# A change to a kernel

A Trainium2 kernel in Tile. Each change is traced through the code before it is run; then its result is given, and at the end why.

## The inputs

From the reference program:

~~~python
D_MODEL = 1024
BATCH = 1
SEQ = 256
DEPTH = 2
HEAD_DIM = 64
GDN_WIDTH = 3 * D_MODEL // 8
CONV_WIDTH = D_MODEL // 4
FOX_WIDTH = D_MODEL - GDN_WIDTH - CONV_WIDTH
MIX_WIDTH = GDN_WIDTH + CONV_WIDTH + FOX_WIDTH
GDN_HEADS = GDN_WIDTH // HEAD_DIM
FOX_HEADS = FOX_WIDTH // HEAD_DIM
GDN_SHORT_CONV = 4
GDN_CHUNK = 64
CONV_KERNEL = 31
FOX_BLOCK = 128
FFN_DENSE = ((8 * D_MODEL // 3 + 127) // 128) * 128
N_EXPERTS = 8
TOP_K = 2
FFN_EXPERT = 7 * D_MODEL // 2
MOE_BLOCK = 128
N_DENSE = (DEPTH + 1) // 2
N_MOE = DEPTH // 2
DEEPNORM_ALPHA = (2 * DEPTH) ** 0.25
DEEPNORM_BETA = (8 * DEPTH) ** -0.25
LN_EPS = 1e-5
NORM_EPS = 1e-6
IN_SIZES = (GDN_WIDTH, GDN_WIDTH, GDN_WIDTH, GDN_HEADS, GDN_HEADS, GDN_WIDTH,
            2 * CONV_WIDTH,
            FOX_WIDTH, FOX_WIDTH, FOX_WIDTH, FOX_HEADS)
IN_COLS = sum(IN_SIZES)
kernel_name = 'hybrid_gdn_conformer_fox_moe_deepnorm'
~~~

The reference program's inputs, by name, type and shape:

~~~text
x: float32 [1, 256, 1024]
w_in: float32 [2, 1024, 3218]
mix_scale: float32 [2, 1024]
w_out: float32 [2, 1024, 1024]
gdn_conv_w: float32 [2, 4, 1152]
gdn_a_log: float32 [2, 6]
gdn_dt_bias: float32 [2, 6]
gdn_norm_w: float32 [2, 64]
cnv_dw_w: float32 [2, 31, 256]
cnv_dw_b: float32 [2, 256]
cnv_ln_g: float32 [2, 256]
cnv_ln_b: float32 [2, 256]
fox_f_bias: float32 [2, 6]
ln_mix_g: float32 [2, 1024]
ln_mix_b: float32 [2, 1024]
ln_ffn_g: float32 [2, 1024]
ln_ffn_b: float32 [2, 1024]
ffn_w1: float32 [1, 1024, 2816]
ffn_w3: float32 [1, 1024, 2816]
ffn_w2: float32 [1, 2816, 1024]
moe_router: float32 [1, 1024, 8]
moe_w1: float32 [1, 8, 1024, 3584]
moe_w3: float32 [1, 8, 1024, 3584]
moe_w2: float32 [1, 8, 3584, 1024]
~~~

## The kernel

This version passes the check below. Parts that the changes do not touch are left out, as marked.

~~~python
from contextlib import ExitStack, nullcontext
import concourse.bass as bass
import concourse.tile as tile
from concourse import mybir
from concourse._compat import with_exitstack
F32 = mybir.dt.float32
F32R = mybir.dt.float32r
I32 = mybir.dt.int32
AF = mybir.ActivationFunctionType
OP = mybir.AluOpType
AX = mybir.AxisListType
PSUM = bass.MemoryType.PSUM
D = 1024
SEQ = 256
NB = 2
HD = 64
H = 6
# ... lines 18 to 23 stand in the diff
ORDER = 'TQVGFKkRCab'
TURNS = [None] + [0] * 21
FFN_DENSE = 2816
FFN_EXPERT = 3584
NE = 8
ALPHA = 4.0 ** 0.25
LN_EPS = 1e-5
NORM_EPS = 1e-6
BIG = 1.0e30
C_Q, C_K, C_V, C_DEC, C_GATE, C_GLU = 0, 384, 768, 1152, 1164, 1548
C_FQ, C_FK, C_FV = 2060, 2444, 2828
R_C4, R_C31, R_CB, R_LG, R_LB, R_MS, R_NW, R_ROWS = 0, 36, 98, 100, 102, 104, 112, 113
@with_exitstack
def tile_hybrid_decoder(ctx: ExitStack, tc: tile.TileContext, x_in, w_in, mix_scale, w_out, gdn_conv_w,
                        gdn_a_log, gdn_dt_bias, gdn_norm_w, cnv_dw_w, cnv_dw_b, cnv_ln_g, cnv_ln_b,
                        fox_f_bias, ln_mix_g, ln_mix_b, ln_ffn_g, ln_ffn_b, ffn_w1, ffn_w3, ffn_w2,
                        moe_router, moe_w1, moe_w3, moe_w2, out, stop=None):
    nc = tc.nc
    V, S, G, T = nc.vector, nc.scalar, nc.gpsimd, nc.tensor
    cst = ctx.enter_context(tc.tile_pool(name="cst", bufs=1))
    wp = {"more": None, "n": 0,
          "base": ctx.enter_context(tc.tile_pool(name="wgt", bufs=1, side="right", reuse_waits="tile"))}
    WB = (3, 2, 2)
    def more_weights(name):
        stack = ctx.enter_context(ExitStack())
        wp["more"] = stack.enter_context(tc.tile_pool(name=name, bufs=1, side="right", reuse_waits="tile"))
        wp["stack"] = stack
    def fewer_weights():
        wp["stack"].close()
        wp["more"] = None
    iot = cst.tile([128, 128], F32, name="iot")
    G.iota(iot, pattern=[[1, 128]], base=0, channel_multiplier=-1, allow_small_or_imprecise_dtypes=True)
    ident = cst.tile([128, 128], F32, name="ident")
    V.tensor_scalar(ident, iot, 0.0, None, op0=OP.is_equal)
    upper = cst.tile([128, 128], F32, name="upper")
    V.tensor_scalar(upper, iot, 0.0, None, op0=OP.is_ge)
    supper = cst.tile([128, 128], F32, name="supper")
    V.tensor_scalar(supper, iot, 0.0, None, op0=OP.is_gt)
    ones = cst.tile([128, 128], F32, name="ones")
    V.memset(ones, 1.0)
    bd = cst.tile([128, 128], F32, name="bd")
    V.memset(bd, 0.0)
    V.memset(bd[:64, :64], 1.0)
    V.memset(bd[64:, 64:], 1.0)
    ubd = cst.tile([128, 128], F32, name="ubd")
    V.tensor_mul(ubd, upper, bd)
    tmp_stack = ctx.enter_context(ExitStack())
    tmp = tmp_stack.enter_context(tc.tile_pool(name="tmp", bufs=1, side="right"))
    jp = tmp.tile([128, 64], F32, name="jp")
    up64 = cst.tile([128, 64], F32, name="up64")
    id64 = cst.tile([128, 64], F32, name="id64")
    msk_dt = cst.tile([128, 64], F32, name="msk_dt")
    for p in range(2):
        V.tensor_copy(jp[64 * p:64 * p + 64], iot[64 * p:64 * p + 64, 64 * p:64 * p + 64])
    V.tensor_scalar(up64, jp, 0.0, None, op0=OP.is_ge)
    V.tensor_scalar(id64, jp, 0.0, None, op0=OP.is_equal)
    V.tensor_scalar(msk_dt, up64, 2.0 * BIG, -BIG, op0=OP.mult, op1=OP.add)
    ci = tmp.tile([128, 64], I32, name="ci")
    ri = tmp.tile([128, 64], I32, name="ri")
    G.iota(ci, pattern=[[1, 64]], base=0, channel_multiplier=0)
    G.iota(ri, pattern=[[0, 64]], base=0, channel_multiplier=1)
    V.tensor_scalar(ri, ri, 63, None, op0=OP.bitwise_and)
    V.tensor_tensor(ri, ri, ci, op=OP.bitwise_xor)
    xr = tmp.tile([128, 64], F32, name="xr")
    V.tensor_copy(xr, ri)
    xlo_ = tmp.tile([128, 64], F32, name="xlo_")
    V.tensor_scalar(xlo_, jp, 0.0, None, op0=OP.is_lt)
    V.tensor_mul(xlo_, xlo_, xr)
    lvl = []
    for k in range(6):
        m = cst.tile([128, 64], F32, name=f"lvl{k}")
        V.tensor_scalar(m, xlo_, float(2 ** (k + 1)), None, op0=OP.is_lt)
        V.scalar_tensor_tensor(m, xlo_, float(2 ** k), m, op0=OP.is_ge, op1=OP.mult)
        lvl.append(m)
    lvl0t = cst.tile([128, 64], F32, name="lvl0t")
    V.tensor_scalar(lvl0t, jp, 0.0, None, op0=OP.is_gt)
    V.tensor_mul(lvl0t, lvl0t, xr)
    V.tensor_scalar(lvl0t, lvl0t, 1.0, None, op0=OP.is_equal)
    tmp_stack.close()
    fmask = cst.tile([128, 384], F32, name="fmask")
    V.tensor_scalar(fmask[:, 0:128], iot, 0.0, BIG, op0=OP.is_gt, op1=OP.mult)
    V.memset(fmask[:, 128:256], 0.0)
    V.tensor_copy(fmask[:, 256:384], fmask[:, 0:128])
    mhalf = cst.tile([128, 16], F32, name="mhalf")
    V.memset(mhalf, -0.5)
    xt = cst.tile([128, NB, D], F32, name="xt")
    for b in range(NB):
        nc.sync.dma_start(xt[:, b, :], x_in[0, b * 128:(b + 1) * 128, :])
    par, small = [], []
    for l in range(2):
        pt = cst.tile([128, 128], F32, name=f"par{l}")
        sm = cst.tile([128, 18], F32, name=f"small{l}")
        par.append(pt)
        small.append(sm)
    rt = cst.tile([128, 8, NE], F32, name="rt")
    def load_params(l, q):
        rows = cst.tile([R_ROWS, 128], F32, name="rows", tag="rows", bufs=1)
        q.dma_start(rows[R_C4:R_C31], gdn_conv_w[l].rearrange("k (i c) -> (k i) c", c=128))
        for i, t in enumerate((gdn_a_log, gdn_dt_bias, fox_f_bias)):
            q.dma_start(small[l][:, 6 * i:6 * i + 6],
                        bass.AP(tensor=t.tensor, offset=t.offset + l * H, ap=[[0, 128], [1, H]]))
        q.dma_start(rows[R_C31:R_CB], cnv_dw_w[l].rearrange("k (i c) -> (k i) c", c=128))
        q.dma_start(rows[R_CB:R_LG], cnv_dw_b[l].rearrange("(i c) -> i c", c=128))
        q.dma_start(rows[R_LG:R_LB], cnv_ln_g[l].rearrange("(i c) -> i c", c=128))
        q.dma_start(rows[R_LB:R_MS], cnv_ln_b[l].rearrange("(i c) -> i c", c=128))
        q.dma_start(rows[R_MS:R_NW], mix_scale[l].rearrange("(i c) -> i c", c=128))
        for s in range(2):
            q.dma_start(rows[R_NW:R_ROWS, 64 * s:64 * s + 64], gdn_norm_w[l].rearrange("(o c) -> o c", o=1))
        return rows
    def turn_params(l, rows, p):
        T.transpose(p[:, :R_ROWS], rows, ident[:R_ROWS, :R_ROWS])
        V.tensor_copy(par[l][:, :R_ROWS], p[:, :R_ROWS])
        V.tensor_scalar(par[l][:, R_MS:R_MS + 3], par[l][:, R_MS:R_MS + 3], par[l][:, R_NW:R_NW + 1], None,
                        op0=OP.mult)
        V.tensor_scalar(par[l][:, R_C31:R_CB], par[l][:, R_C31:R_CB], 0.5, None, op0=OP.mult)
        S.activation(small[l][:, 0:6], small[l][:, 0:6], AF.Exp)
        V.tensor_scalar(small[l][:, 0:6], small[l][:, 0:6], -1.0, None, op0=OP.mult)
    def bcast_row(dst, src_row):
        nc.gpsimd.dma_start(dst, bass.AP(tensor=src_row.tensor, offset=src_row.offset, ap=[[0, 128], [1, D]]))
    rows_ = [load_params(0, nc.scalar), None]
# ... lines 144 to 160 stand in the diff
            T.matmul(o, a[0], b[0], start=first and i == 0, stop=False)
            if wide:
                T.matmul(o, a[1], b[0], start=False, stop=False)
            else:
                T.matmul(o, a[0], b[1], start=False, stop=False)
        for i, (a, b) in enumerate(terms):
            if wide:
                T.matmul(o, a[0], b[1], start=False, stop=last and i == n - 1)
            else:
                T.matmul(o, a[1], b[0], start=False, stop=last and i == n - 1)
    def rsqrt_small(dst, src, n, eps, scale, pool):
        V.tensor_scalar(dst, src, scale, eps, op0=OP.mult, op1=OP.add)
        G.tensor_tensor(dst, dst, mhalf[:, :n], op=OP.pow)
    xhl = [cst.tile([128, 8, SEQ], F32R, name=n) for n in ("xth", "xtl")]
    def transpose_x(b, mk):
        for g in range(2):
            p = mk()
            for j in range(4):
                k = 4 * g + j
                T.transpose(p[:, j * 128:(j + 1) * 128], xt[:, b, k * 128:(k + 1) * 128], ident)
            pv = p.rearrange("p (j t) -> p j t", j=4)
            hi = xhl[0][:, 4 * g:4 * g + 4, b * 128:(b + 1) * 128]
            lo = xhl[1][:, 4 * g:4 * g + 4, b * 128:(b + 1) * 128]
            S.activation(hi, pv, AF.Copy)
            V.tensor_sub(lo, pv, hi.bitcast(F32))
    def layer_norm_block(b, y, gam, bet, lp):
        xb = xt[:, b, :]
        r = lp.tile([128, D], F32, name="lnr", tag="lnr", bufs=2) if y else xb
        for h, yy in enumerate(y or ()):
            V.scalar_tensor_tensor(r[:, 512 * h:512 * h + 512], xb[:, 512 * h:512 * h + 512], ALPHA, yy,
                                   op0=OP.mult, op1=OP.add)
        st = lp.tile([128, 2, 6], F32, name="lnst", tag="lnst", bufs=2)
        for h in range(2):
            V.bn_stats(st[:, h, :], r[:, 512 * h:512 * h + 512])
        mv = lp.tile([128, 2], F32, name="lnmv", tag="lnmv", bufs=2)
        V.bn_aggr(mv, st)
        rs = lp.tile([128, 1], F32, name="lnrs", tag="lnrs", bufs=2)
        rsqrt_small(rs, mv[:, 1:2], 1, LN_EPS, 1.0, lp)
        V.scalar_tensor_tensor(r, r, mv[:, 0:1], gam, op0=OP.subtract, op1=OP.mult)
        V.scalar_tensor_tensor(xb, r, rs, bet, op0=OP.mult, op1=OP.add)
    def store_x(src):
        for b in range(NB):
            nc.sync.dma_start(out[0, b * 128:(b + 1) * 128, :], src[:, b, :])
    def mixer(l):
        W = w_in[l].rearrange("(j p) c -> p j c", p=128)
        P = par[l]
        if wp["more"]:
            fewer_weights()
        with ExitStack() as es:
            mp = es.enter_context(tc.tile_pool(name=f"mixed{l}", bufs=1, reuse_waits="tile"))
            ps = es.enter_context(tc.tile_pool(name=f"mps{l}", bufs=1, space=PSUM, reuse_waits="tile"))
            inner = es.enter_context(ExitStack())
            gp = inner.enter_context(tc.tile_pool(name=f"mix{l}", bufs=1, reuse_waits="tile"))
# ... lines 214 to 223 left out
            mix = [mp.tile([128, 8, SEQ], F32R, name=n, tag=n) for n in ("mxh", "mxl")]
            def put_mixed(i, t, src, f):
                hi, lo = mix[0][:, i, t], mix[1][:, i, t]
                S.activation(hi, src, AF.Copy, scale=f)
                V.scalar_tensor_tensor(lo, src, f, hi.bitcast(F32), op0=OP.mult, op1=OP.subtract)
            turns = []
            def in_turn():
                k = turns.pop(0) if turns else None
                return nullcontext() if k is None else tc.issue_after(chain[min(k, len(chain) - 1)])
            def proj_tiles(c0, n, use):
                i = 0
                while i < n:
                    k = min(2, n - i)
                    w = load(W[:, :, c0 + 128 * i:c0 + 128 * (i + k)], 8, 128 * k)
                    for a in range(k):
                        p = pj()
                        with in_turn():
                            mm3(p[:, :SEQ], [((w[0][:, j, a * 128:a * 128 + 128], w[1][:, j, a * 128:a * 128 + 128]),
                                              (xhl[0][:, j, :], xhl[1][:, j, :])) for j in range(8)],
                                True, True, False)
                        use(i + a, p[:, :SEQ])
                    i += k
            def proj_tok(c0, n, use):
                w = load(W[:, :, c0:c0 + n], 8, n)
                for b in range(NB):
                    p = pj()
                    t = slice(b * 128, b * 128 + 128)
                    with in_turn():
                        mm3(p[:, :n], [((xhl[0][:, j, t], xhl[1][:, j, t]), (w[0][:, j, :], w[1][:, j, :]))
# ... lines 253 to 255 left out
            gs = gp.tile([128, NB, GW], F32, name="gs")
            def use_dz(b, p):
                V.tensor_copy(dz[:, b, :], p[:, 0:12])
                S.activation(gs[:, b, 0:244], p[:, 12:256], AF.Silu)
            proj_tok(C_DEC, 256, use_dz)
            sm = small[l]
            def softplus(dst, z, n):
                e = gp.tile([128, NB, 6], F32, name="spe", tag="spe", bufs=2)
                V.scalar_tensor_tensor(e, z, -1.0, z, op0=OP.mult, op1=OP.min)
                S.activation(e, e, AF.Exp)
                S.activation(e, e, AF.Ln, bias=1.0)
                V.scalar_tensor_tensor(dst, z, 0.0, e, op0=OP.max, op1=OP.add)
            gg = gp.tile([128, NB, H], F32, name="gg")
            V.tensor_add(dz[:, :, 0:6], dz[:, :, 0:6], sm[:, None, 6:12].to_broadcast([128, NB, H]))
            softplus(gg, dz[:, :, 0:6], 6)
            V.tensor_mul(gg, gg, sm[:, None, 0:6].to_broadcast([128, NB, H]))
            bet = gp.tile([128, NB, H], F32, name="bet")
            S.activation(bet, dz[:, :, 6:12], AF.Exp, scale=-1.0)
# ... lines 274 to 277 left out
            for b in range(NB):
                T.matmul(pg[:, 12 * b:12 * b + 6], ubd, gg[:, b, :], start=True, stop=True)
                T.matmul(pg[:, 12 * b + 6:12 * b + 12], bd, gg[:, b, :], start=True, stop=True)
            V.tensor_copy(gcs.rearrange("p b k h -> p (b k h)"), pg[:, :24])
            egc = gp.tile([128, NB, H], F32, name="egc")
            S.activation(egc, gcs[:, :, 0, :], AF.Exp)
            egd = gp.tile([128, NB, H], F32, name="egd")
            V.tensor_sub(egd, gcs[:, :, 1, :], gcs[:, :, 0, :])
            S.activation(egd, egd, AF.Exp)
            egl = gp.tile([128, 4, 3], F32, name="egl")
            pg = g1()
            for b in range(NB):
                for p in range(2):
                    for hp in range(2):
                        T.matmul(pg[64 * hp:64 * hp + 64, 3 * (2 * b + p):3 * (2 * b + p) + 3],
                                 bd[:, 64 * p:64 * p + 64], gg[:, b, hp::2], start=True, stop=True)
            S.activation(egl.rearrange("p c i -> p (c i)"), pg[:, :12], AF.Exp)
            DT = []
            for b in range(NB):
                r = gp.tile([128, H, 64], F32, name="drow", tag="sc", bufs=4)
                G.tensor_mul(r, up64[:, None, :].to_broadcast([128, H, 64]),
                             gg[:, b, :, None].to_broadcast([128, H, 64]))
                p = g1()
                T.matmul(p[:, :384], bd, r.rearrange("p h c -> p (h c)"), start=True, stop=True)
                d = gp.tile([128, H, 64], F32, name="dt", tag="dt", bufs=2)
                V.tensor_sub(d, p[:, :384].rearrange("p (h c) -> p h c", h=H),
                             gcs[:, b, 0, :, None].to_broadcast([128, H, 64]))
                V.tensor_tensor(d, d, msk_dt[:, None, :].to_broadcast([128, H, 64]), op=OP.min)
                S.activation(d, d, AF.Exp)
                DT.append(d)
            def short_conv(g, keep):
                def use(i, p):
                    ch = 3 * g + i
                    cv = gp.tile([128, SEQ], F32, name="cv", tag="cv", bufs=6)
                    c = R_C4 + 27 + ch
                    S.activation(cv, p, AF.Copy, scale=P[:, c:c + 1])
# ... lines 314 to 357 left out
            for b in range(NB):
# ... lines 359 to 362 left out
                kn = scaled(kt[b], rk[b], "kn", "sc", 4)
# ... lines 364 to 372 left out
            def in_chunk(b, left, name):
                p = g1(), g1()
                for h in range(H):
                    hp, i = h % 2, h // 2
                    hs = slice(64 * hp, 64 * hp + 64)
# ... lines 378 to 497 left out
            def fox_heads(tiles):
                for i in tiles:
# ... lines 500 to 505 left out
                    for hp in range(2):
                        h = 2 * i + hp
                        hs = slice(64 * hp, 64 * hp + 64)
# ... lines 509 to 526 left out
                        pt = f1()
# ... lines 528 to 541 left out
            def recurrence():
# ... lines 543 to 562 left out
                for b in range(NB):
# ... lines 564 to 566 left out
                    for c in range(2):
# ... lines 568 to 571 left out
                        else:
                            pve, pvo = g1(), g1()
                            for h in range(H):
                                hp, i = h % 2, h // 2
                                hs = slice(64 * hp, 64 * hp + 64)
# ... lines 577 to 582 left out
                            for h in range(H):
                                hp, i = h % 2, h // 2
                                hs = slice(64 * hp, 64 * hp + 64)
# ... lines 586 to 590 left out
                        if n < 3:
# ... lines 592 to 600 left out
                            else:
                                V.tensor_mul(sn, ST, egl[:, n, :, None].to_broadcast([128, 3, 64]))
# ... lines 603 to 611 left out
                    OA.append(o)
            steps = dict(R=recurrence, Q=queries, V=values, G=glu, C=long_conv, F=fox_values, K=lambda: fox_qk(0, 2),
# ... lines 614 to 617 left out
            for b in range(NB):
                sq = gp.tile([128, H, HD], F32, name="osq", tag="sc", bufs=4)
                S.activation(sq, OA[b], AF.Square)
# ... lines 621 to 624 left out
                V.tensor_mul(og, OA[b], gs[:, b, :].rearrange("p (h d) -> p h d", h=H))
# ... lines 626 to 628 left out
                for i in range(3):
                    T.transpose(p[:, 128 * i:128 * i + 128], ov[:, 128 * i:128 * i + 128], ident)
                    put_mixed(i, slice(128 * b, 128 * b + 128), p[:, 128 * i:128 * i + 128],
                              P[:, R_MS + i:R_MS + 1 + i])
            for b in range(NB):
                p = f1()
                for i in range(2):
                    T.transpose(p[:, 128 * i:128 * i + 128], ca[:, i, b * 128:b * 128 + 128], ident)
                st = gp.tile([128, 6], F32, name="cst", tag="cst", bufs=2)
# ... lines 638 to 645 left out
                for i in range(2):
                    T.transpose(p[:, 128 * i:128 * i + 128], cn[:, 128 * i:128 * i + 128], ident)
                m = gp.tile([128, 2, 128], F32, name="mb", tag="mb", bufs=2)
                for i in range(2):
                    S.activation(m[:, i, :], p[:, 128 * i:128 * i + 128], AF.Silu,
                                 bias=P[:, R_LB + i:R_LB + i + 1], scale=P[:, R_LG + i:R_LG + i + 1])
                    put_mixed(3 + i, slice(128 * b, 128 * b + 128), m[:, i, :], P[:, R_MS + 3 + i:R_MS + 4 + i])
            inner.close()
            more_weights(f"more{l}")
            gp = es.enter_context(tc.tile_pool(name=f"ln{l}", bufs=1, reuse_waits="tile"))
            gam = gp.tile([128, D], F32, name="gam")
            bta = gp.tile([128, D], F32, name="bta")
            bcast_row(gam, ln_mix_g[l])
            bcast_row(bta, ln_mix_b[l])
            WO = w_out[l].rearrange("(k p) d -> p k d", p=128)
            py = [[pj(), pj()], [g1(), g1()]]
            wo = [load(WO[:, 2 * k:2 * k + 2, :], 2, D, ("base", "more")[k // 2]) for k in range(4)]
            for b in range(NB):
                t = slice(b * 128, b * 128 + 128)
                for k, (hi, lo) in enumerate(wo):
                    for hf in range(2):
                        cc = slice(512 * hf, 512 * hf + 512)
                        mm3(py[b][hf], [((mix[0][:, 2 * k + q, t], mix[1][:, 2 * k + q, t]),
                                         (hi[:, q, cc], lo[:, q, cc])) for q in range(2)], k == 0, k == 3, True)
                layer_norm_block(b, py[b], gam, bta, gp)
# ... lines 671 to 674 left out
    xh, xl = [t.rearrange("p a b -> p (a b)").rearrange("p (b d) -> p b d", b=NB) for t in xhl]
    logits = cst.tile([128, NB, NE], F32, name="logits")
    def route(b, mk, lp):
        xT = lp.tile([128, 8, 128], F32, name="xT", tag="xT", bufs=2)
        for g in range(2):
            p = mk()
            for j in range(4):
                k = 4 * g + j
                T.transpose(p[:, 128 * j:128 * j + 128], xt[:, b, 128 * k:128 * k + 128], ident)
            pv = p.rearrange("p (j t) -> p j t", j=4)
            if g == 0:
                S.activation(xT[:, 0:4, :], pv, AF.Copy)
# ... lines 687 to 689 left out
        for j in range(8):
            T.matmul(p[:, :NE], xT[:, j, :], rt[:, j, :], start=(j == 0), stop=(j == 7))
        V.tensor_copy(logits[:, b, :], p[:, :NE])
        split(xt[:, b, :], xh[:, b, :], xl[:, b, :])
    def dense_ffn(l):
        li = l // 2
        W1 = ffn_w1[li].rearrange("(j p) f -> p j f", p=128)
        W3 = ffn_w3[li].rearrange("(j p) f -> p j f", p=128)
        W2 = ffn_w2[li].rearrange("(k p) d -> p k d", p=128)
        with ExitStack() as es:
            gp = es.enter_context(tc.tile_pool(name="ffn", bufs=1, reuse_waits="tile"))
            ps = es.enter_context(tc.tile_pool(name="fps", bufs=1, space=PSUM, reuse_waits="tile"))
            gam = gp.tile([128, D], F32, name="gam")
            bta = gp.tile([128, D], F32, name="bta")
            bcast_row(gam, ln_ffn_g[l])
            bcast_row(bta, ln_ffn_b[l])
            py = [[ps.tile([128, 512], F32, name="py", tag="py", bufs=4) for hf in range(2)] for b in range(NB)]
            nf = FFN_DENSE // 128
            def down(w2, hs, g, bs=range(NB)):
                for b in bs:
                    t = slice(b * 128, b * 128 + 128)
                    for hf in range(2):
                        cc = slice(512 * hf, 512 * hf + 512)
                        mm3(py[b][hf], [((hh[:, t], hl[:, t]), (w2[0][:, a, cc], w2[1][:, a, cc]))
                                        for a, (hh, hl) in enumerate(hs)], g == 0, g == nf // 2 - 1, True)
            pend = None
            for g in range(nf // 2):
                w1 = load(W1[:, :, 256 * g:256 * g + 256], 8, 256)
                w3 = load(W3[:, :, 256 * g:256 * g + 256], 8, 256)
                hs = []
                for a in range(2):
                    ph = ps.tile([128, 2, SEQ], F32, name="ph", tag="ph", bufs=4)
                    for m, w in ((0, w1), (1, w3)):
                        mm3(ph[:, m, :], [((w[0][:, j, a * 128:a * 128 + 128], w[1][:, j, a * 128:a * 128 + 128]),
                                           (xhl[0][:, j, :], xhl[1][:, j, :])) for j in range(8)], True, True, False)
                    h = gp.tile([128, SEQ], F32, name="h", tag="h", bufs=3)
                    S.activation(h, ph[:, 0, :], AF.Silu)
                    V.tensor_mul(h, h, ph[:, 1, :])
                    hh = gp.tile([128, SEQ], F32R, name="hh", tag="hh", bufs=5)
                    hl = gp.tile([128, SEQ], F32R, name="hl", tag="hl", bufs=5)
                    split(h, hh, hl)
                    hs.append((hh, hl))
                if pend and g < nf // 2 - 1:
                    down(*pend)
                    pend = None
                w2 = load(W2[:, 2 * g:2 * g + 2, :], 2, D)
                last, pend = pend, (w2, hs, g)
            for b in range(NB):
                for pd in (last, pend):
                    down(*pd, [b])
                layer_norm_block(b, py[b], gam, bta, gp)
                transpose_x(b, lambda: ps.tile([128, 512], F32, name="pxT", tag="ph", bufs=4))
    def moe(l):
        li = l // 2
        with ExitStack() as es:
            gp = es.enter_context(tc.tile_pool(name="moe", bufs=1, reuse_waits="tile"))
            ps = es.enter_context(tc.tile_pool(name="eps", bufs=1, space=PSUM, reuse_waits="tile"))
            def t1():
# ... lines 748 to 757 stand in the diff
            G.iota(later, pattern=[[1, NE], [-1, NE]], base=0, channel_multiplier=0,
                   allow_small_or_imprecise_dtypes=True)
            V.tensor_scalar(later, later, 0.0, None, op0=OP.is_gt)
            e_idx = gp.tile([128, NE], F32, name="e_idx")
            G.iota(e_idx, pattern=[[1, NE]], base=0, channel_multiplier=0, allow_small_or_imprecise_dtypes=True)
            sq = [128, NE, NE]
            def ranks(dst, v, n):
                sh = [128, n, NE, NE]
                other = v[:, :, None, :].to_broadcast(sh)
                own = v[:, :, :, None].to_broadcast(sh)
# ... lines 768 to 771 left out
                V.tensor_mul(eq, eq, later[:, None].to_broadcast(sh))
                V.tensor_add(gt, gt, eq)
                V.tensor_reduce(dst, gt, axis=AX.X, op=OP.add)
            rank = gp.tile([128, NB, NE], F32, name="rank")
            ranks(rank, logits, NB)
            V.tensor_scalar(sel, rank, 2.0, None, op0=OP.is_lt)
            p = t1()
            T.matmul(p[:, 0:NE], supper, sel[:, 0, :], start=True, stop=True)
            T.matmul(p[:, NE:2 * NE], ones, sel[:, 0, :], start=True, stop=False)
            T.matmul(p[:, NE:2 * NE], supper, sel[:, 1, :], start=False, stop=True)
            T.matmul(p[:, 2 * NE:3 * NE], ones, sel[:, 0, :], start=True, stop=False)
            T.matmul(p[:, 2 * NE:3 * NE], ones, sel[:, 1, :], start=False, stop=True)
            pos = gp.tile([128, NB, NE], F32, name="pos")
            V.scalar_tensor_tensor(pos, p[:, :2 * NE].rearrange("p (b e) -> p b e", b=NB), 1.0, sel,
                                   op0=OP.add, op1=OP.mult)
            V.tensor_scalar(pos, pos, -1.0, None, op0=OP.add)
            cnt = gp.tile([128, NE], F32, name="cnt")
            V.tensor_copy(cnt, p[:, 2 * NE:3 * NE])
            slots = gp.tile([128, SEQ], F32, name="slots")
            G.iota(slots, pattern=[[1, SEQ]], base=0, channel_multiplier=0, allow_small_or_imprecise_dtypes=True)
            posj = gp.tile([128, NB, NE], F32, name="posj")
            gatej = gp.tile([128, NB, NE], F32, name="gatej")
            def gather(k, g, pos=posj):
                oh = gp.tile([128, NB, 128], F32R, name="oh", tag="oh", bufs=2)
                for b in range(NB):
                    V.tensor_scalar(oh[:, b, :], slots[:, 128 * g:128 * g + 128], pos[:, b, k:k + 1], None,
                                    op0=OP.is_equal)
                pt = t1()
                for b in range(NB):
# ... lines 801 to 809 stand in the diff
                            kk = 4 * q + j
# ... lines 811 to 819 stand in the diff
                    cc = slice(512 * hf, 512 * hf + 512)
                    yh = gp.tile([128, 512], F32R, name="yh", tag="yh", bufs=2)
                    yl = gp.tile([128, 512], F32R, name="yl", tag="yl", bufs=2)
                    split(gr["y"][hf], yh, yl)
                    for b in range(NB):
                        p = t1()
                        T.matmul(p, gr["ohT"][:, b, :], yh, start=True, stop=False)
                        T.matmul(p, gr["ohT"][:, b, :], yl, start=False, stop=True)
                        V.scalar_tensor_tensor(xt[:, b, cc], p, gatej[:, b, k:k + 1], xt[:, b, cc],
                                               op0=OP.mult, op1=OP.add)
# ... lines 830 to 888 stand in the diff
            V.tensor_sub(gate, logits, mx[:, :, 0:1].to_broadcast([128, NB, NE]))
            S.activation(gate, gate, AF.Exp)
            V.tensor_mul(gate, gate, sel)
            V.tensor_reduce(mx[:, :, 1:2], gate, axis=AX.X, op=OP.add)
            V.reciprocal(mx[:, :, 1:2], mx[:, :, 1:2])
            V.tensor_mul(gate, gate, mx[:, :, 1:2].to_broadcast([128, NB, NE]))
            for b in range(NB):
                S.activation(xt[:, b, :], xt[:, b, :], AF.Copy, scale=ALPHA)
            key = gp.tile([128, 1, NE], F32, name="key")
            V.tensor_copy(key[:, 0, :], cnt)
            V.memset(key[:, :, 0:1], 1.0e6)
            erank = gp.tile([128, 1, NE], F32, name="erank")
            ranks(erank, key, 1)
            job = gp.tile(sq, F32, name="job")
            V.tensor_tensor(job, erank.to_broadcast(sq), e_idx[:, :, None].to_broadcast(sq),
                            op=OP.is_equal)
            by = gp.tile(sq, F32, name="by")
            def by_job(dst, v):
                V.tensor_mul(by, job, v[:, None, :].to_broadcast(sq))
                V.tensor_reduce(dst, by, axis=AX.X, op=OP.add)
            order = gp.tile([128, 2 * NE + 1], F32, name="order")
            by_job(order[:, 0:NE], e_idx)
            for b in range(NB):
                by_job(posj[:, b, :], pos[:, b, :])
                by_job(gatej[:, b, :], gate[:, b, :])
            by_job(order[:, NE:2 * NE], cnt)
            V.tensor_tensor(order[:, 2 * NE:], order[:, NE:NE + 1], order[:, NE + 2:NE + 3], op=OP.max)
            V.tensor_tensor(order[:, 2 * NE:], order[:, 2 * NE:], order[:, NE + 3:NE + 4], op=OP.max)
            order_i = gp.tile([128, 2 * NE + 1], I32, name="order_i")
# ... lines 918 to 932 stand in the diff
        return store_x(xt)
    rows_[1] = load_params(1, nc.gpsimd)
    dense_ffn(0)
    if stop == "ffn0":
        return store_x(xt)
    mixer(1)
    if stop == "mix1":
        return store_x(xt)
    moe(1)
    store_x(xt)
_INS = ['x', 'w_in', 'mix_scale', 'w_out', 'gdn_conv_w', 'gdn_a_log', 'gdn_dt_bias', 'gdn_norm_w', 'cnv_dw_w',
        'cnv_dw_b', 'cnv_ln_g', 'cnv_ln_b', 'fox_f_bias', 'ln_mix_g', 'ln_mix_b', 'ln_ffn_g', 'ln_ffn_b',
        'ffn_w1', 'ffn_w3', 'ffn_w2', 'moe_router', 'moe_w1', 'moe_w3', 'moe_w2']
_OUTS = [((1, 256, 1024), 'float32')]
def kernel(**inputs):
    import numpy as _np
    import concourse.bacc as _bacc
    import concourse.tile as _tile
    from concourse import mybir as _mybir
    from concourse.bass_utils import run_bass_kernel_spmd as _run
    nc = _bacc.Bacc("TRN2", target_bir_lowering=False, num_devices=1)
    arrays, args = {}, []
    for name in _INS:
        a = _np.ascontiguousarray(inputs[name])
        arrays[f"in_{name}_dram"] = a
        args.append(nc.dram_tensor(f"in_{name}_dram", a.shape, _mybir.dt.from_np(a.dtype), kind="ExternalInput").ap())
    for i, (shape, dtype) in enumerate(_OUTS):
        dt = _mybir.dt.from_np(_np.dtype(dtype))
        args.append(nc.dram_tensor(f"out_{i}_dram", shape, dt, kind="ExternalOutput").ap())
    with _tile.TileContext(nc, schedule_with_timeline_sim=True) as tc:
        tile_hybrid_decoder(tc, *args)
    r = _run(nc, [arrays], core_ids=[0])
    return r.results[0]["out_0_dram"]
~~~

## The check

Each version is built for the chip and then run in the instruction-level simulator with its race detector on. The run must end, and the outputs must be finite and agree with the reference within bounds. A version can fail by a data race, a semaphore race, a deadlock, NaN or inf, wrong values, a read of memory that it has not written, or a refusal by the build. The simulator fills memory that was never written with NaN and refuses most reads of bytes that still belong to an earlier tile. Tile gives a tile its slot at its first write; tiles of one tag take their slots in the order in which the code first writes them, while other ready work may be reordered; a deadlock over slots is found when the kernel is built. The race detector takes semaphore waits and drains, with what follows from them, as order. Queue order serves between TensorE's matmuls and transposes, except in the row-tile case below; on another engine it does not order a compute instruction's write after an earlier compute instruction's read, whatever the distance. It also counts as data races, when nothing orders them, two engines on one PSUM bank and 32-partition quadrant, reads included; two matmuls from different row tiles of one tiling mode into one bank and quadrant; and two Pool instructions in which different Q7 cores both read or both write the same 16 partitions, the cores being counted from each operand's start partition. A wait on an engine's compute instruction covers its earlier compute instructions. Most reads of SBUF or PSUM bytes last written under another tensor's name are refused, padding included.

## Change 1, to the kernel above

~~~diff
--- before.py
+++ after.py
@@ -18,6 +18,7 @@
 GW = 384
 CW = 256
 CK = 31
+HB = 3
 POOL_TAPS = 8
 PB = dict(pj=2, g1=3, f1=3)
 PL, PO = 'pj', 'g1'
@@ -144,17 +145,24 @@
     def split(src, hi, lo):
         S.activation(hi, src, AF.Copy)
         V.tensor_sub(lo, src, hi.bitcast(F32))
-    def load(src, a, b, which=None):
+    def stage(src, a, b, which=None):
         if which is None:
             which = ("base", "more")[wp["n"] % 2] if wp["more"] else "base"
             wp["n"] += 1
-        t = []
-        for name, n, dt in zip(("w", "whi", "wlo"), WB, (F32, F32R, F32R)):
-            x = wp[which].tile([128, 2048], dt, name=name, tag=name, bufs=n)
-            t.append(x[:, :a * b].rearrange("p (a b) -> p a b", a=a))
-        nc.sync.dma_start(t[0], src)
-        split(*t)
-        return t[1:]
+        t = wp[which].tile([128, 2048], F32, name="w", tag="w", bufs=WB[0])
+        t = t[:, :a * b].rearrange("p (a b) -> p a b", a=a)
+        nc.sync.dma_start(t, src)
+        return which, t
+    def parts(staged):
+        which, w = staged
+        r = []
+        for name, n in (("whi", WB[1]), ("wlo", WB[2])):
+            t = wp[which].tile([128, 2048], F32R, name=name, tag=name, bufs=n)
+            r.append(t[:, :w.shape[1] * w.shape[2]].rearrange("p (a b) -> p a b", a=w.shape[1]))
+        split(w, *r)
+        return r
+    def load(*args):
+        return parts(stage(*args))
     def mm3(o, terms, first, last, wide):
         n = len(terms)
         for i, (a, b) in enumerate(terms):
@@ -748,10 +756,6 @@
                 return ps.tile([128, 512], F32, name="t1", tag="t1", bufs=2)
             def t2():
                 return ps.tile([128, 512], F32, name="ph", tag="ph", bufs=2)
-            gam = gp.tile([128, D], F32, name="gam")
-            bta = gp.tile([128, D], F32, name="bta")
-            bcast_row(gam, ln_ffn_g[l])
-            bcast_row(bta, ln_ffn_b[l])
             sel = gp.tile([128, NB, NE], F32, name="sel")
             gate = gp.tile([128, NB, NE], F32, name="gate")
             later = gp.tile([128, NE, NE], F32, name="later")
@@ -801,9 +805,8 @@
                     T.transpose(pt[:, 128 * b:128 * b + 128], oh[:, b, :].bitcast(F32), ident)
                 ohT = gp.tile([128, NB, 128], F32R, name="ohT", tag="ohT", bufs=3)
                 V.tensor_copy(ohT, pt[:, :256].rearrange("p (b t) -> p b t", b=NB))
-                xg = []
-                for src, nm in ((xh, "xgh"), (xl, "xgl")):
-                    d = gp.tile([128, 8, 128], F32R, name=nm, tag=nm, bufs=3)
+                xg = gp.tile([128, 8, 2, 128], F32R, name="xg", tag="xg", bufs=3)
+                for i, src in enumerate((xh, xl)):
                     for q in range(2):
                         p = t1()
                         for j in range(4):
@@ -811,9 +814,34 @@
                             for b in range(NB):
                                 T.matmul(p[:, 128 * j:128 * j + 128], src[:, b, 128 * kk:128 * kk + 128],
                                          oh[:, b, :], start=(b == 0), stop=(b == NB - 1))
-                        S.activation(d[:, 4 * q:4 * q + 4, :], p.rearrange("p (j t) -> p j t", j=4), AF.Copy)
-                    xg.append(d)
-                return {"k": k, "x": xg, "ohT": ohT}
+                        S.activation(xg[:, 4 * q:4 * q + 4, i, :], p.rearrange("p (j t) -> p j t", j=4), AF.Copy)
+                return {"k": k, "x": xg, "oh": oh, "ohT": ohT, "packed": False}
+            def pack(gr):
+                oh = gp.tile([128, NB, 2, 64], F32, name="oh2")
+                V.tensor_copy(oh, gr["oh"][:, :, None, 0:64].bitcast(F32).to_broadcast([128, NB, 2, 64]))
+                x = gp.tile([128, 8, 2, 64], F32R, name="xp")
+                V.tensor_copy(x, gr["x"][:, :, :, 0:64])
+                pt = t1()
+                for b in range(NB):
+                    T.transpose(pt[:, 128 * b:128 * b + 128], oh[:, b].rearrange("p s t -> p (s t)"), ident)
+                ohT = gp.tile([128, NB, 128], F32R, name="ohT", tag="ohT", bufs=3)
+                V.tensor_copy(ohT, pt[:, :256].rearrange("p (b t) -> p b t", b=NB))
+                return dict(gr, x=x, ohT=ohT, packed=True)
+            def flat(a):
+                return a.rearrange("p s t -> p (s t)")
+            def mm_packed(o, terms, first, last):
+                n = len(terms)
+                for i, (a, b) in enumerate(terms[:-1]):
+                    T.matmul(o, flat(a), b[0], start=first and i == 0, stop=False)
+                for a, b in terms:
+                    T.matmul(o[:64], a[:, 0, :], b[1], start=False, stop=False)
+                a, b = terms[-1]
+                T.matmul(o, flat(a), b[0], start=first and n == 1, stop=last)
+            def sum_parts(p, name):
+                t = gp.tile([64, 256], F32, name=name, tag=name, bufs=1)
+                S.activation(t, p[64:], AF.Copy)
+                V.tensor_add(t, t, p[:64])
+                return t
             def scatter(gr):
                 k = gr["k"]
                 for hf in range(2):
@@ -830,59 +858,93 @@
             def rows(w, e):
                 w = w[li, e:e + 1] if isinstance(e, int) else w[li, bass.ds(e, 1)]
                 return w.rearrange("o (j p) f -> p (o j) f", p=128)
-            def first(gs, W, f0):
+            def first(gs, W, f0, get):
                 n = 512 // len(gs)
                 p = t2()
                 k = 8 // (3 - len(gs))
                 for j in range(0, 8, k):
-                    hi, lo = load(W[:, j:j + k, f0:f0 + n], k, n)
+                    hi, lo = get(W[:, j:j + k, f0:f0 + n], k, n)
                     for i, gr in enumerate(gs):
-                        mm3(p[:, n * i:n * i + n], [((gr["x"][0][:, j + q, :], gr["x"][1][:, j + q, :]),
-                                                     (hi[:, q, :], lo[:, q, :])) for q in range(k)],
-                            j == 0, j + k == 8, True)
+                        o, x = p[:, n * i:n * i + n], gr["x"]
+                        if gr["packed"]:
+                            mm_packed(o, [(x[:, j + q], (hi[:, q, :], lo[:, q, :])) for q in range(k)],
+                                      j == 0, j + k == 8)
+                        else:
+                            mm3(o, [((x[:, j + q, 0, :], x[:, j + q, 1, :]), (hi[:, q, :], lo[:, q, :]))
+                                    for q in range(k)], j == 0, j + k == 8, True)
                 return p
-            def second(gs, hT, W2, k0, start, stop):
+            def second(gs, hT, W2, k0, start, stop, get):
                 nt = 4 // len(gs)
                 if start:
                     for gr in gs:
                         gr["y"] = [ps.tile([128, 512], F32, name="py", tag="py", bufs=4) for hf in range(2)]
                 for q in range(0, nt, 2):
-                    hi, lo = load(W2[:, k0 + q:k0 + q + 2, :], 2, D)
-                    for i, gr in enumerate(gs):
-                        ts = [slice((i * nt + q + k) * 128, (i * nt + q + k) * 128 + 128) for k in range(2)]
+                    hi, lo = get(W2[:, k0 + q:k0 + q + 2, :], 2, D)
+                    for gr, ht in zip(gs, hT):
                         for hf in range(2):
                             cc = slice(512 * hf, 512 * hf + 512)
-                            mm3(gr["y"][hf], [((hT[0][:, t], hT[1][:, t]), (hi[:, k, cc], lo[:, k, cc]))
-                                              for k, t in enumerate(ts)], start and q == 0, stop and q + 2 == nt, True)
+                            w = [(hi[:, k, cc], lo[:, k, cc]) for k in range(2)]
+                            if gr["packed"]:
+                                mm_packed(gr["y"][hf], [(ht[:, q + k], w[k]) for k in range(2)],
+                                          start and q == 0, stop and q + 2 == nt)
+                            else:
+                                mm3(gr["y"][hf], [((ht[:, 0, q + k, :], ht[:, 1, q + k, :]), w[k]) for k in range(2)],
+                                    start and q == 0, stop and q + 2 == nt, True)
                 if stop:
                     for gr in gs:
                         scatter(gr)
-            def run(jobs, groups=None):
-                pend = nxt = None
-                groups = groups or [gather(jobs[0][1], g) for g in jobs[0][2]]
-                for i, (e, k, gs) in enumerate(jobs):
-                    W1, W3, W2 = rows(moe_w1, e), rows(moe_w3, e), rows(moe_w2, e)
-                    n = 512 // len(gs)
-                    nf = FFN_EXPERT // n
-                    for f in range(nf):
-                        p1 = first(groups, W1, n * f)
-                        p3 = first(groups, W3, n * f)
+            def expert(e, groups, pend, get, ahead=None):
+                W1, W3, W2 = rows(moe_w1, e), rows(moe_w3, e), rows(moe_w2, e)
+                n = 512 // len(groups)
+                m = n // 128
+                nf = FFN_EXPERT // n
+                made = None
+                for f in range(nf):
+                    p1 = first(groups, W1, n * f, get)
+                    p3 = first(groups, W3, n * f, get)
+                    hs = []
+                    for i, gr in enumerate(groups):
+                        a, b, w = p1[:, n * i:n * i + n], p3[:, n * i:n * i + n], 128
+                        if gr["packed"]:
+                            a, b, w = sum_parts(a, "pa"), sum_parts(b, "pb"), 64
                         h = gp.tile([128, 512], F32, name="h", tag="h", bufs=2)
-                        S.activation(h, p1, AF.Silu)
-                        V.tensor_mul(h, h, p3)
-                        if pend:
-                            second(*pend)
+                        h = h[:w, :n]
+                        S.activation(h, a, AF.Silu)
+                        V.tensor_mul(h, h, b)
+                        hs.append(h)
+                    if pend:
+                        second(*pend)
+                    hT = []
+                    ht = gp.tile([128, 1024], F32R, name="hT", tag="hT", bufs=2)
+                    for i, (gr, h) in enumerate(zip(groups, hs)):
+                        w = h.shape[0]
                         pt = t1()
-                        for q in range(4):
-                            T.transpose(pt[:, 128 * q:128 * q + 128], h[:, 128 * q:128 * q + 128], ident)
-                        hh = gp.tile([128, 512], F32R, name="hh", tag="hh", bufs=2)
-                        hl = gp.tile([128, 512], F32R, name="hl", tag="hl", bufs=2)
-                        split(pt, hh, hl)
-                        pend = (groups, (hh, hl), W2, n // 128 * f, f == 0, f == nf - 1)
-                        if f == nf - 3 and i + 1 < len(jobs):
-                            nxt = [gather(jobs[i + 1][1], g) for g in jobs[i + 1][2]]
-                    groups = nxt
-                second(*pend)
+                        for q in range(m):
+                            T.transpose(pt[:, w * q:w * q + w], h[:, 128 * q:128 * q + 128], ident[:w, :w])
+                        t = ht[:, 512 * i:512 * i + 2 * w * m]
+                        src = pt[:, :w * m].rearrange("p (q t) -> p q t", q=m)
+                        if gr["packed"]:
+                            t = t.rearrange("p (q s t) -> p q s t", q=m, s=2)
+                            split(src, t[:, :, 0, :], t[:, :, 1, :])
+                        else:
+                            t = t.rearrange("p (s q t) -> p s q t", q=m, s=2)
+                            split(src, t[:, 0], t[:, 1])
+                        hT.append(t)
+                    pend = (groups, hT, W2, m * f, f == 0, f == nf - 1, get)
+                    if f == nf - 3 and ahead:
+                        made = ahead()
+                return pend, made
+            def run(ks, g, groups=None, ahead=None):
+                pend, nxt = None, groups or [gather(ks[0], g)]
+                for k, kn in zip(ks, ks[1:] + [None]):
+                    pend, nxt = expert(experts[k], nxt, pend, load,
+                                       ahead if kn is None else lambda: [gather(kn, g)])
+                return pend, nxt
+            def whole_job(groups, ready):
+                ready = list(ready)
+                def get(*src):
+                    return ready.pop(0) if ready else load(*src, "more")
+                second(*expert(experts[1], groups, None, get)[0])
             first_job = gather(0, 0, pos)
             mx = gp.tile([128, NB, 2], F32, name="mx")
             V.tensor_reduce(mx[:, :, 0:1], logits, axis=AX.X, op=OP.max)
@@ -918,15 +980,28 @@
             V.tensor_copy(order_i, order)
             over = nc.values_load(order_i[0:1, 2 * NE:2 * NE + 1], min_val=0, max_val=SEQ,
                                   skip_runtime_bounds_check_because="a count of 256 tokens")
+            many = nc.values_load(order_i[0:1, NE + 1:NE + 2], min_val=0, max_val=SEQ,
+                                  skip_runtime_bounds_check_because="a count of 256 tokens")
             experts = [0] + [nc.values_load(order_i[0:1, k:k + 1], engines=[mybir.EngineType.SP], min_val=0,
                                             max_val=NE - 1,
                                             skip_runtime_bounds_check_because="a rank of 8 experts")
                              for k in range(1, NE)]
-            run([(experts[k], k, [0, 1] if k == 1 else [0]) for k in range(NE)], [first_job])
+            pend, big = run([k for k in range(NE) if k != 1], 0, [first_job], lambda: [gather(1, 0), gather(1, 1)])
+            second(*pend)
+            W1, W3 = [rows(w, experts[1]) for w in (moe_w1, moe_w3)]
+            ready = [stage(w, 8, 256, "base") for w in (W1[:, :, 0:256], W3[:, :, 0:256])]
+            ready = [parts(t) for t in ready]
+            gb = wp["base"].tile([128, 2048], F32, name="gb", tag="w", bufs=WB[0]).rearrange("p (r d) -> p r d", r=2)
+            bcast_row(gb[:, 0, :], ln_ffn_g[l])
+            bcast_row(gb[:, 1, :], ln_ffn_b[l])
+            with tc.If(many < 193) as few:
+                whole_job([big[0], pack(big[1])], ready)
+            with few.Else():
+                whole_job(big, ready)
             with tc.If(over > 128):
-                run([(experts[k], k, [1]) for k in (0, 2, 3)])
+                second(*run([0, 2, 3], 1)[0])
             for b in range(NB):
-                layer_norm_block(b, None, gam, bta, gp)
+                layer_norm_block(b, None, gb[:, 0, :], gb[:, 1, :], gp)
     nc.gpsimd.dma_start(rt, moe_router[0].rearrange("(j p) e -> p j e", p=128))
     mixer(0)
     if stop == "mix0":
~~~

### Trace

1. Hunks in order.
   - `HB = 3` adds a constant that no printed line uses.
   - `load` splits into `stage` (tag "w", DMA) and `parts` (tags "whi", "wlo").
   - `gam` and `bta` leave the moe pool.
   - `gather` fills one `xg` [128,8,2,128] (bufs 3) and also returns `oh`.
   - New functions are `pack`, `flat`, `mm_packed` and `sum_parts`.
   - `first` and `second` take `get` and a packed arm. `run` becomes `expert`, `run` and `whole_job`, with tag "hT" replacing "hh" and "hl".
   - The tail adds `many`, two staged weights, `gb` in base tag "w" and an If/Else, and changes the body of the `over` block.

2. Space. Removed: gam and bta, 8 KiB. `xg` is 8 KiB x 3 against 2 x 4 x 3, equal. `hT` is 4 x 2 against 2 x 2 x 2, equal. Added: oh2 1 KiB, xp 4 KiB, pa 1, pb 1. The net is -1 KiB. PSUM stays t1 2 + ph 2 + py 4 = 8 banks.

3. `stage`/`parts`. `stage` gives t[:, :a*b] viewed as p a b, and `parts` reads `w.shape[1]` = a and `w.shape[2]` = b. For 8 x 256 that is 2048 columns. `load(*args)` runs the same DMA and split as before, and each part is written by `split` before any matmul reads it.

4. Do three live `xg` and `ohT` suffice? In `run([0,2,...,7])`, job 7 calls `ahead` at f = nf-3 = 4 of 7, which makes big[0] and big[1]. Job 6 had its last `first` long before, and its scatter ran in `second(*pend)` at f = 0 of job 7. Live are 7, big0 and big1: three of three. `pack` then takes a third `ohT` after `second(*pend)` has scattered job 7, so big0, big1 and the packed one make three. `oh` has two slots: big0's and big1's. `pack` reads big[1]'s, and no gather comes in between. In the `over` block both branches are done. No cycle.

5. Slots of base "w" (3). `ready` stages two tiles and `gb` takes the third. `gb` is read at the very end, so can anything starve meanwhile? Inside `whole_job`, `get` pops the two ready pairs and then calls `load(*src, "more")`, which leaves base alone. In the `over` block `load` alternates base and more; base has the two slots left by the staged tiles, whose splits precede the If. Tile takes slots from a pool of free ones, so `gb` costs one slot and blocks none. A strict rotation would cycle here, but allocation is from a free pool. `whi` and `wlo` of base hold the two ready pairs, which are last read at f = 0 of the whole job; nobody else asks for base there.

6. Pops against requests. With two groups n = 256 and k = 8//(3-2) = 8, so `first` calls `get` once: W1[:, 0:8, 0:256], then W3 the same. `ready` holds W1 and W3 in that order. `list(ready)` is copied per branch, so Else also starts with both.

7. has_written in `first`, packed. Groups 0 and 1 share a bank, columns 0:256 and 256:512. The Trainium skill's PSUM page says a second `first_mm` clears the first group's bits over the bank. Group 0 makes all its matmuls at the single j = 0 and stops, then group 1 starts. Cleared bits do not touch finished data. With one group k = 4, and only one group is in the bank.

8. `mm_packed`, 8 terms. Seven wide matmuls come first, i = 0 with start over all 128 partitions; then eight into `o[:64]`; then the last wide one with stop. In `second`, n = 2: one, then two, then one. The start always precedes and covers all four quadrants, so every later add finds its bits set. All use K = 128 rows, hence one row tile, and TensorE order serves. Stationary `flat(a)` is [128,128]; its columns 0:64 are hi and 64:128 are lo. Rows 0:63 get hi·whi + hi·wlo, and rows 64:127 get lo·whi: the three products of `mm3`.

9. `sum_parts`. ScalarE reads PSUM partitions 64 to 127 into SBUF 0 to 63; the start partitions are quadrant multiples. VectorE adds `p[:64]`, a single PSUM input. Both touch different quadrants of one bank, and the add waits through `t`. pa and pb have a slot each and are consumed into h before the next f.

10. h and hT. Tag "h" has two slots and two tiles per f; the f transposes come before the f+1 activations. Packed: `h[:64, :256]`, two transposes [64,128] with `ident[:64,:64]` into pt columns 0:64 and 64:128. `src` is [128,2,64]; `t` = ht[:, 512:768] as q s t; split writes s = 0 and 1, exactly what `flat(ht[:, q+k])` reads. Columns 768:1024 stay unwritten and unread. Unpacked, m = 2: ht[:, 0:512] as s q t, read `ht[:, 0, q+k, :]`. m = 4 fills 1024. `second(*pend)` at each f precedes the new hT, so two slots do.

11. `pack` and scatter. oh2 repeats slots 0:63 twice; its transpose gives rows 0:63 and 64:127 the same one-hots. Scatter's matmul over 128 rows therefore adds the hi and lo halves of y. `xp` copies tokens 0:63 with F32R output. Limit: `many < 193` means at most 192 tokens, positions up to 191, group 1 slot up to 63. `order[NE+1]` is `cnt` of job 1, the job that `gather(1, ·)` and `experts[1]` use.

12. PSUM py: two groups x two halves = four slots. The preceding `second(*pend)` has scattered job 7. Else overwrites `gr["y"]` of big with new tiles and starts them itself, so no stale handle is read.

13. Registers and `over`. `many` is loaded like `over`, from `order_i`, column NE+1, written by the `tensor_copy` above. `experts[1]` lives on SP, and only `nc.sync.dma_start` uses it. `run([0,2,3], 1)` makes its own group; `ahead` is None on the last job, and `second` closes it. The job 1 second half is done in `whole_job`, and `over` ignores NE+1.

14. `gb`: both rows are written by `bcast_row` before the Ifs and read as `gb[:, 0, :]` and `gb[:, 1, :]` under the same name; 2 x 1024 fills the tile.

15. Weighing. No fault was met. The riskiest new access is `gb` held in a rotating weight tag across the `over` block; it is closed by `load(*src, "more")` in the whole job and by two free base slots afterwards. Next is the Else arm over shared tiles, which Tile must order itself. The forecast is that the version passes.

Verdict before the run: it passes the check (chance of passing: 82 in 100).

### Result

The version deadlocked.

~~~text
DeadlockException: Deadlock detected!
Tile w_17573 (needed by I-17504, BassTileConditionalBlock from kernel.py::1001) is waiting for a slot of tag 'w' (without tag= or offset=, a tile's tag is its name) of pool 'wgt' (bufs=3); only 1 of that tag's slots is held (by gb_13211), but this control-flow block can't start until as many are free as its body uses.
If the tiles on a line above must be live at the same time, raise bufs= for their tag or give some of them another tag.
  line 1037, in kernel: with _tile.TileContext(nc, schedule_with_timeline_sim=True) as tc:
~~~

## Trying a fix

Pool 'wgt' is `wp["base"]`; its tag 'w' has three slots. The message puts the waiting block at kernel.py::1001, which, counted from the last hunk's header, is `with tc.If(over > 128):`. The new line `gb = wp["base"].tile(...)` takes one slot, and `layer_norm_block` reads it only after that block. Inside, `run([0, 2, 3], 1)` loads dozens of weight tiles, alternating pools, so the body uses all three base slots. All must be free before the block starts, but `gb_13211` is released only after it: a cycle. Step 5 counted the two remaining slots as enough. A repair must keep the body off base 'w'. Loading from "more", as `whole_job` does, supplies that; a separate `gb` would cost 8 KiB. The branches over `many` already avoid base.

~~~diff
--- before.py
+++ after.py
@@ -935,8 +935,8 @@
                         made = ahead()
                 return pend, made
-            def run(ks, g, groups=None, ahead=None):
+            def run(ks, g, groups=None, ahead=None, get=load):
                 pend, nxt = None, groups or [gather(ks[0], g)]
                 for k, kn in zip(ks, ks[1:] + [None]):
-                    pend, nxt = expert(experts[k], nxt, pend, load,
+                    pend, nxt = expert(experts[k], nxt, pend, get,
                                        ahead if kn is None else lambda: [gather(kn, g)])
                 return pend, nxt
@@ -1000,5 +1000,5 @@
                 whole_job(big, ready)
             with tc.If(over > 128):
-                second(*run([0, 2, 3], 1)[0])
+                second(*run([0, 2, 3], 1, get=lambda *src: load(*src, "more"))[0])
             for b in range(NB):
                 layer_norm_block(b, None, gb[:, 0, :], gb[:, 1, :], gp)
~~~

The `over` body now asks base for nothing, including the final `second`, which receives `get` through `pend`, so `gb` can stay live. It asks "more" for tags that `whole_job` has released: three 'w', two 'whi', two 'wlo', consumed one load at a time. No tile or byte is added. The remaining risk is a fault that the build error hid, in the packed arithmetic or the two branches over shared tiles; the recounts of those found none. Chance of passing: 83 in 100.

The patched version passed the check.

The run confirms that the deadlock is gone and that no second fault showed on the paths that it took; the patched version was not run on a chip. The patch cures the fault. It gives up base weight slots for the `over` loads, so the loads there all go to "more" instead of alternating between the two pools. "A repair must keep the body off base 'w'" is too strong: moving `gb` out of tag "w", or creating it after the block, would also break the cycle.

## Why change 1 failed

The deciding rule is the message's: where the body's own tiles hold none of a tag's slots yet, a control-flow block cannot start until as many slots of that tag are free as its body uses. `gb` cannot be released first, because the layer norm also reads `xt`, which the block's `scatter` writes. Before the change, `gam` and `bta` lay in the moe pool, outside tag "w", so nothing that lived across the block held a weight slot.

On a chip. The build stops while the instructions are being ordered, so no program exists and nothing reaches a chip.

The trace in hindsight. Step 5 went wrong. It asked whether anything could starve while `gb` lives, then closed with "base has the two slots left by the staged tiles" and "`gb` costs one slot and blocks none". It assumed that a block takes slots one at a time, as straight-line code does, so that two of three would be enough for the loads to cycle through.

Step 15 repeated the error, naming `gb` as the riskiest access and closing it with "two free base slots afterwards". Its other ground, `load(*src, "more")` in the whole job, holds, and the patched version extends it to the `over` block. The space sum in step 2 and the slot counts of step 4 recount correctly.

To carry over. When a tile that shares a rotating tag stays live across a conditional block, count the slots of that tag that the block's body uses: where the body's own tiles hold none of them yet, they must all be free before the block starts, and a tile read only after the block keeps its slot.
